# A change to a kernel

A Trainium2 kernel in raw Bass. Each change is traced through the code before it is run; then its result is given, and at the end why.

## The inputs

From the reference program:

~~~python
D_MODEL = 1024
BATCH = 1
SEQ = 256
DEPTH = 1
CHUNK = 64
N_MEM = 256
EPS = 1e-6
ROPE_THETA = 10000.0
RET_HEADS = 4
RET_DK = 64
RET_DV = 128
SWA_HEADS = 4
SWA_KV_HEADS = 2
SWA_DH = 64
SWA_WINDOW = 128
SWA_WIN_CHUNKS = SWA_WINDOW // CHUNK
MEM_HEADS = 4
MEM_DH = 64
N_EXPERTS = 32
TOP_K = 4
D_EXPERT = D_MODEL
SWIGLU_LIMIT = 7.0
SWIGLU_ALPHA = 1.702
MOE_BLOCK = 256
RET_QK_W = RET_HEADS * RET_DK
RET_V_W = RET_HEADS * RET_DV
SWA_Q_W = SWA_HEADS * SWA_DH
SWA_KV_W = SWA_KV_HEADS * SWA_DH
MEM_Q_W = MEM_HEADS * MEM_DH
MEM_KV_W = 2 * MEM_HEADS * MEM_DH
MIX_WIDTH = RET_V_W + SWA_Q_W + MEM_Q_W
IN_SPLITS = (RET_QK_W, RET_QK_W, RET_V_W, RET_V_W, SWA_Q_W, SWA_KV_W, SWA_KV_W, MEM_Q_W)
IN_WIDTH = RET_QK_W * 2 + RET_V_W * 2 + SWA_Q_W + SWA_KV_W * 2 + MEM_Q_W
kernel_name = "hybrid_retention_swa_memory_moe_block"
_drawn_inputs = setup_inputs
def setup_inputs(seed: int = 0) -> dict:
    key = jax.random.key(seed)
    ks = jax.random.split(key, 24)
    f32 = jnp.float32
    nrm = lambda k, shape, s: jax.random.normal(k, shape, f32) * s
    gain = lambda k, shape: 1.0 + 0.02 * jax.random.normal(k, shape, f32)
    x = jax.random.normal(ks[0], (BATCH, SEQ, D_MODEL), f32)
    mem = jax.random.normal(ks[1], (BATCH, N_MEM, D_MODEL), f32)
    offsets = jax.random.randint(ks[2], (BATCH, 1), 0, 64, dtype=jnp.int32) * CHUNK
    positions = (offsets + jnp.arange(SEQ, dtype=jnp.int32)[None, :]).astype(jnp.int32)
    return {
        "x": x,
        "mem": mem,
        "positions": positions,
        "g_mix": gain(ks[3], (DEPTH, D_MODEL)),
        "g_mem": gain(ks[4], (DEPTH, D_MODEL)),
        "w_in": nrm(ks[5], (DEPTH, D_MODEL, IN_WIDTH), D_MODEL ** -0.5),
        "w_mem_kv": nrm(ks[6], (DEPTH, D_MODEL, MEM_KV_W), D_MODEL ** -0.5),
        "swa_q_gain": gain(ks[7], (DEPTH, SWA_DH)),
        "swa_k_gain": gain(ks[8], (DEPTH, SWA_DH)),
        "swa_sinks": nrm(ks[9], (DEPTH, SWA_HEADS), 0.5),
        "mem_q_gain": gain(ks[10], (DEPTH, MEM_DH)),
        "mem_k_gain": gain(ks[11], (DEPTH, MEM_DH)),
        "w_out": nrm(ks[12], (DEPTH, MIX_WIDTH, D_MODEL), MIX_WIDTH ** -0.5),
        "g_ffn": gain(ks[13], (DEPTH, D_MODEL)),
        "w_router": nrm(ks[14], (DEPTH, D_MODEL, N_EXPERTS), D_MODEL ** -0.5),
        "b_router": nrm(ks[15], (DEPTH, N_EXPERTS), 0.01),
        "w_up": nrm(ks[16], (DEPTH, N_EXPERTS, D_MODEL, 2 * D_EXPERT), D_MODEL ** -0.5),
        "b_up": nrm(ks[17], (DEPTH, N_EXPERTS, 2 * D_EXPERT), 0.01),
        "w_down": nrm(ks[18], (DEPTH, N_EXPERTS, D_EXPERT, D_MODEL), D_EXPERT ** -0.5),
        "b_down": nrm(ks[19], (DEPTH, N_EXPERTS, D_MODEL), 0.01),
    }
def setup_inputs(seed=0):
    import zlib
    import numpy as np
    out = dict(_drawn_inputs(seed))
    spreads = {}
    factors = {'g_mem': 7.977,
     'swa_q_gain': 19.191,
     'swa_k_gain': 27.685,
     'swa_sinks': 8.0,
     'mem_q_gain': 6.196,
     'mem_k_gain': 5.577,
     'b_up': 36.727,
     'b_down': 42.49,
     'g_ffn': 4.505,
     'b_router': 7.242}
    for name, (base, spread) in spreads.items():
        noise = np.random.default_rng([zlib.crc32(name.encode()), seed]).standard_normal(out[name].shape)
        drawn = base * np.exp(spread * noise) if base else spread * noise
        out[name] = __import__('jax').numpy.asarray(drawn.astype(out[name].dtype))
    for name, factor in factors.items():
        out[name] = (out[name] * factor).astype(out[name].dtype)
    return out
~~~

## The kernel

This version passes the check below. Parts that the changes do not touch are left out, as marked.

~~~python
from contextlib import ExitStack
import numpy as np
import concourse.bass as bass
from concourse import mybir
P = 128
CHUNK = 64
EPS = 1e-6
ROPE_THETA = 10000.0
RET_HEADS, RET_DV = 4, 128
SWA_HEADS, SWA_KV_HEADS = 4, 2
MEM_HEADS = 4
DH = 64
TOP_K = 4
LIMIT = 7.0
ALPHA = 1.702
SCALE = DH ** -0.5
MASKED = -1e30
FAR = 1e9
GONE = 3.0e38
SLOTS = 64
RING = 12
SLOT_COLS = 4096
F32 = mybir.dt.float32
I32 = mybir.dt.int32
U32 = mybir.dt.uint32
ALU = mybir.AluOpType
ACT = mybir.ActivationFunctionType
AX_X = mybir.AxisListType.X
TWO_PI_HI = 6.28125
TWO_PI_MID = float(np.float32(np.round((2 * np.pi - TWO_PI_HI) * 2.0 ** 20) / 2.0 ** 20))
TWO_PI_LO = float(np.float32(2 * np.pi - TWO_PI_HI - TWO_PI_MID))
ROUND = 12582912.0
PI = float(np.float32(np.pi)) - 2.0 ** -22
CONST_WIDTHS = {"ident": P, "iota": SLOTS, "half": 2, "row": 18, "before": P, "inv": DH // 2, "band": 6, "dist": 3 * P}
CONST_AT = {}
CONST_COLS = 0
for _name, _width in CONST_WIDTHS.items():
    CONST_AT[_name] = (CONST_COLS, CONST_COLS + _width)
    CONST_COLS += _width
KEPT_CONSTS, EARLY_CONSTS = CONST_AT["row"][1], CONST_AT["before"][1]
ROW_WIDTHS = {"swa_q": DH, "swa_k": DH, "mem_q": DH, "mem_k": DH, "sinks": SWA_HEADS, "b_router": 32}
ROW_AT = {}
ROW_COLS = 0
for _name, _width in ROW_WIDTHS.items():
    ROW_AT[_name] = (ROW_COLS, ROW_COLS + _width)
    ROW_COLS += _width
def shape_constants(n_experts):
    c = np.zeros((P, CONST_COLS), np.float32)
    def put(name, a):
        lo, hi = CONST_AT[name]
        c[:a.shape[0], lo:hi] = a
    p = np.arange(P)
    put("ident", np.eye(P))
    dist, band = [], []
    for key0, frame0, frames in ((0, 0, 2 * P), (P, P, P)):
        m, n = key0 + p[:, None], frame0 + np.arange(frames)[None, :]
        dist.append(np.where(m // CHUNK <= n // CHUNK, np.abs(n - m), FAR))
    put("dist", np.concatenate(dist, 1))
    for frame0, keys in ((0, P), (P, 2 * P)):
        n, m = frame0 + p[:, None], np.arange(0, keys, CHUNK)[None, :]
        ahead = n // CHUNK - m // CHUNK
        band.append(np.where((ahead >= 0) & (ahead <= 1), 0.0, MASKED))
    put("band", np.concatenate(band, 1))
    inv = np.float32(ROPE_THETA) ** (-np.arange(0, DH, 2, dtype=np.float32) / np.float32(DH))
    put("inv", np.broadcast_to(inv.astype(np.float32), (P, DH // 2)))
    put("iota", np.broadcast_to(np.arange(SLOTS), (P, SLOTS)))
    put("before", p[:, None] < p[None, :])
    put("half", np.broadcast_to(np.arange(2), (P, 2)))
    pair = np.arange(18) % (n_experts // 2)
    put("row", p[:, None] % n_experts - 2.0 * pair[None, :])
    return c
def layer_kernel(nc, x, mem, x_turned, mem_turned, positions, w_mq, w_in, w_mem_kv, small_params, w_out_rows, w_router, w_moe, b_up,
                 b_down, constants, out):
    _, S, D = x.shape
    E = w_router.shape[2]
    F = b_up.shape[2] // 2
    TILES = S // P
    KD = D // P
    KF = F // P
    PAIRS = E // 2
    BLOCKS = S // SLOTS
    N = 512
    MQ_BANKS = RV_BANKS = RET_O_BANKS = (2, 7)
    MIXED_BANKS = (0, 1, 3, 4)
    HEAD_BANKS = (5, 6, 0, 1)
    RET_BANKS = (3, 2, 7, 4)
    H2_BANKS, H2_LAST = (2, 7, 5, 6), 3
    ROUTE_BANKS = (2, 5)
    FIRST_GATHER_BANKS, GATHER_BANKS = (6, 7), (1, 3)
    DOWN_BANKS, TURN_BANKS, BACK_BANK = (0, 2), (0, 1), 2
    RESULT_BANKS = (4, 5, 6, 7)
    assert (S, D, F, E) == (256, 1024, 1024, P // 4) and mem.shape[1] == S
    MIX_CHUNKS = 8
    UP_CHUNKS = KD
    DOWN_CHUNKS = KF // 2
    PAIR_CHUNKS = UP_CHUNKS + DOWN_CHUNKS
    TWOS = PAIR_CHUNKS // 2
    assert RING == PAIR_CHUNKS
    HALVED, SINGLES = 3, 10
    TWO_LOADS = [int(sum(3 if j < HALVED else 2 if j < SINGLES else 1.5 for j in (2 * d, 2 * d + 1))) for d in range(TWOS)]
    FIRST_PIECES = (0, 1, 2, 4, KD)
    GAIN_COLS = 3 * KD
    with ExitStack() as ctx:
        def sb(name, shape, dt=F32):
            return ctx.enter_context(nc.sbuf_tensor(name, shape, dt))
        def sem(name):
            return ctx.enter_context(nc.semaphore(name))
        psum = ctx.enter_context(nc.psum_tensor("psum", [P, 8, N], F32))
        everything = sb("everything", [P, RING * SLOT_COLS + 7896])
        count_i = everything[0:1, RING * SLOT_COLS + 7895:].bitcast(I32)
        ring = everything[:, 0:RING * SLOT_COLS].rearrange("p (s c) -> p s c", s=RING)
        at = [RING * SLOT_COLS]
        def carve(cols):
            at[0] += cols
            assert at[0] < everything.shape[1]
            return everything[:, at[0] - cols:at[0]]
        def tiles(a, t=TILES):
            return a.rearrange("p (t n) -> p t n", t=t)
        def taken(slot, *widths):
            at, parts = slot * SLOT_COLS, []
            for n in widths:
                parts.append(everything[:, at:at + n])
                at += n
            assert at <= (slot + 1) * SLOT_COLS
            return parts
        norm_gain = carve(GAIN_COLS)
        xy = carve(TILES * D).rearrange("p (t d) -> p t d", t=TILES)
        const = carve(KEPT_CONSTS)
        bup_rows = carve(N)
        gatesT = tiles(carve(TILES * P))
        gates = tiles(carve(TILES * E))
        place = tiles(carve(TILES * (BLOCKS * E + 2)))
        whose = carve(P)
        rs_ffn = carve(TILES)
        sel_and_gated = carve(2 * TILES * P)
        sel, gated = (tiles(a) for a in (sel_and_gated[:, 0:TILES * P], sel_and_gated[:, TILES * P:]))
        back = tiles(carve(TILES * P))
        expert_start = at[0]
        XT_cols, actT_cols, Y, sig = carve(KD * P), carve(KF * P), carve(D), carve(N)
        XT, actT = (a.rearrange("p (k s) -> p k s", k=KD) for a in (XT_cols, actT_cols))
        glu, lin = Y[:, 0:N], Y[:, N:2 * N]
        def borrowed(buffer, *widths):
            at, parts = 0, []
            for n in widths:
                parts.append(buffer[:, at:at + n])
                at += n
            assert at <= buffer.shape[1]
            return parts
        angle, cos2, sin2, cosr, sinr, pos_f = borrowed(XT_cols, 4 * TILES * (DH // 2), *[TILES * DH] * 4, TILES)
        angle = angle.rearrange("p (a t n) -> p a t n", a=4, t=TILES)
        cos2, sin2, cosr, sinr = (tiles(a) for a in (cos2, sin2, cosr, sinr))
        pos_i = pos_f.bitcast(I32)
        wr, param, router = borrowed(actT_cols, KD * E, ROW_COLS, TILES * E * 5 + SLOTS)
        wr = wr.rearrange("p (k e) -> p k e", k=KD)
        logits, chosen, spared, powers, spots = (tiles(router[:, i * TILES * E:(i + 1) * TILES * E]) for i in range(5))
        iota_one = router[:, TILES * E * 5:]
        ones, before, small, late_const = borrowed(Y, P, P, 224, CONST_COLS - EARLY_CONSTS)
        dist = late_const[:, CONST_AT["dist"][0] - EARLY_CONSTS:]
        swa_gain, = borrowed(sig, 6 * DH)
        swa_gain = swa_gain.rearrange("p (h d) -> p h d", h=6)
        w_mq_sb, mem_sb = taken(0, KD * 256, TILES * D)
        w_mq_sb = w_mq_sb.rearrange("p (k n) -> p k n", k=KD)
        mem_sb = mem_sb.rearrange("p (t d) -> p t d", t=TILES)
        w_group = [everything[:, n * SLOT_COLS:(n + 1) * SLOT_COLS] for n in (1, 2, 3, 9)]
        w_mem = everything[:, 10 * SLOT_COLS:11 * SLOT_COLS]
        memP, mqT, mkT, sqT, mk = taken(4, 2048, 512, 512, 512, 512)
        memT_cols, mv, decay = taken(5, KD * S, 512, RET_HEADS * 3 * P)
        rv, retP_cols, rqk, rkT = taken(6, 1024, RET_HEADS * 3 * P, 1024, 512)
        swaP, sv, sqk = taken(7, SWA_HEADS * 3 * P, 256, 768)
        rg, tmpA, tmpB, mq = taken(8, 1024, 1024, 1024, 512)
        catT, hT_cols = taken(11, 2048, KD * S)
        hT_and_gains = everything[:, 12 * SLOT_COLS - KD * S:12 * SLOT_COLS + GAIN_COLS]
        turns = rg[:, 512:512 + 2 * TILES * (DH // 2)].rearrange("p (a t n) -> p a t n", a=2, t=TILES)
        rope_r = tiles(retP_cols[:, 0:1024])
        retP, decay = (a.rearrange("p (h n) -> p h n", h=RET_HEADS) for a in (retP_cols, decay))
        rqT = mq.rearrange("p (g n) -> p g n", g=2)
        rkT, sqT, mqT, mkT = (a.rearrange("p (g n) -> p g n", g=2) for a in (rkT, sqT, mqT, mkT))
        rope_s = tiles(swaP[:, 0:768])
        swaP = swaP.rearrange("p (h n) -> p h n", h=SWA_HEADS)
        swaPT = hT_cols[:, 0:SWA_HEADS * 3 * P].rearrange("p (h n) -> p h n", h=SWA_HEADS)
        memP = memP.rearrange("p (h t n) -> p h t n", h=MEM_HEADS, t=TILES)
        memT, hT, catT = (a.rearrange("p (k n) -> p k n", k=KD) for a in (memT_cols, hT_cols, catT))
        memPT = memT.rearrange("p (h b) n -> p h b n", b=2)
        mk, mv, rv, rqk, sv, sqk, rg, mq = (tiles(a) for a in (mk, mv, rv, rqk, sv, sqk, rg, mq))
        skT = tmpB[:, 768:1024]
        w_group_sb = [a.rearrange("p (k n) -> p k n", k=KD) for a in w_group]
        w_mem_sb = w_mem.rearrange("p (k n) -> p k n", k=KD)
        w_out = (w_group[3], w_mem)
        w_out_sb = [a.rearrange("p (k n) -> p k n", k=KD) for a in w_out]
        slots = [ring[:, s, :] for s in range(RING)]
        two_slots = [ring[:, s:s + 2, :].rearrange("p s c -> p (s c)") for s in range(0, RING, 2)]
        used = [0]
        def cols(n):
            used[0] += n
            assert used[0] <= small.shape[1]
            return small[:, used[0] - n:used[0]]
        ss_mem, rs_mem = cols(TILES), cols(TILES)
        ss_x, rs_x = cols(TILES), cols(TILES)
        ss_mk, rs_mk = cols(8), cols(8)
        ss_mq, rs_mq = cols(8), cols(8)
        ss_s, rs_s = cols(12), cols(12)
        ss_ret, rs_ret = cols(8), cols(8)
        ss_half, ss_ffn = cols(4), cols(TILES)
        mem_max, mem_neg, mem_sum, mem_inv = cols(8), cols(8), cols(8), cols(8)
        swa_max, swa_neg, swa_sum, swa_sink, swa_inv = cols(8), cols(8), cols(8), cols(8), cols(8)
        minus_half = cols(16)
        posf = cols(TILES)
        top_v = cols(16).rearrange("p (t j) -> p t j", t=TILES)
        top_neg, top_sum, top_inv = cols(TILES), cols(TILES), cols(TILES)
        top_g = cols(8).rearrange("p (t j) -> p t j", t=TILES)
        count_f = cols(1)
        def constant(name):
            lo, hi = CONST_AT[name]
            return const[:, lo:hi] if hi <= KEPT_CONSTS else late_const[:, lo - EARLY_CONSTS:hi - EARLY_CONSTS]
        def parameter(name):
            lo, hi = ROW_AT[name]
            return param[:, lo:hi]
        ident = constant("ident")
        ones_ready = sem("ones_ready")
        const_in, x_in, mem_in = (
            sem("const_in"), [sem("x_in0"), sem("x_in1")], [sem("mem_in0"), sem("mem_in1")])
        pos_in, params_in, router_in = sem("pos_in"), sem("params_in"), sem("router_in")
        xT_in, memT_in = [sem(f"xT_in{i}") for i in range(len(FIRST_PIECES) - 1)], sem("memT_in")
        swa_w_in = [sem(f"swa_w_in{i}") for i in range(len(FIRST_PIECES) - 1)]
        bup_in, bdown_in, out_written = sem("bup_in"), sem("bdown_in"), sem("out_written")
        w_mq_in, w_mem_in = sem("w_mq_in"), sem("w_mem_in")
        w_group_in, w_out_in = [sem(f"w_group_in{n}") for n in range(3)], [sem(f"w_out_in{n}") for n in range(2)]
        two_in = [sem(f"two_in{d}") for d in range(TWOS)]
        fifth_in, seventh_in, ninth_in, tenth_half_in = (
            sem("fifth_in"), sem("seventh_in"), sem("ninth_in"), sem("tenth_half_in"))
        quarters_in = [sem(f"quarter_in{i}") for i in range(4)]
        half_used = sem("half_used")
        slot_used = sem("slot_used")
        dve_step, pool_step = sem("dve_step"), sem("pool_step")
        squares = {n: sem(f"squares_{n}") for n in ("mem", "x", "mk", "mq", "swa", "ret", "ffn")}
        sums = {n: sem(f"sums_{n}") for n in ("mk", "mq", "swa", "ret")}
        rstd = {n: sem(f"rstd_{n}") for n in ("mem", "x", "mk", "mq", "swa", "ret", "ffn")}
        angles_ready, trig_ready, decay_ready = sem("angles_ready"), sem("trig_ready"), sem("decay_ready")
        rotation_ready = sem("rotation_ready")
        memT_ready, hT_ready = sem("memT_ready"), sem("hT_ready")
        mkv_done, mv_ready, mk_ready = sem("mkv_done"), sem("mv_ready"), sem("mk_ready")
# ... lines 242 to 250 left out
        swa_scored, swa_max_ready, swa_exp, swaP_ready = (
            sem("swa_scored"), sem("swa_max_ready"), sem("swa_exp"), sem("swaP_ready"))
        ret_scored, retP_ready = sem("ret_scored"), sem("retP_ready")
        memP_turned, memPT_ready = sem("memP_turned"), sem("memPT_ready")
        swaP_turned, swaPT_ready = sem("swaP_turned"), sem("swaPT_ready")
        mem_read, swa_read, ret_read = sem("mem_read"), sem("swa_read"), sem("ret_read")
        cat_mem, cat_swa, ret_gated, ret_turned, cat_ret = (
            sem("cat_mem"), sem("cat_swa"), sem("ret_gated"), sem("ret_turned"), sem("cat_ret"))
# ... lines 259 to 276 left out
        def pair_used(q):
            return q * PAIR_CHUNKS + (MIX_CHUNKS + PAIR_CHUNKS)
        block = ctx.enter_context(nc.Block())
        def overflowing(eng):
            eng.wait_ge(count_ready, 1)
            return eng.value_load(count_i[0:1, 0:1], min_val=0, max_val=S) > SLOTS
        def further_blocks(eng, pair):
            with eng.Fori(0, BLOCKS - 1) as b:
                with eng.Fori(0, PAIRS) as p:
                    pair(b * PAIRS + p, p)
        def x_piece(i):
            return slice((KD - FIRST_PIECES[i + 1]) * S, (KD - FIRST_PIECES[i]) * S + (0 if i else GAIN_COLS))
        @block.sync
        def _(sp):
# ... lines 291 to 310 left out
            def two_chunks(idx):
                return w_moe[bass.ds(idx, 1)].rearrange("o r c -> (o r) c")
            def chunk(n):
                return w_moe[n // 2, :, n % 2 * SLOT_COLS:(n % 2 + 1) * SLOT_COLS]
            def first_chunk(j):
                sp.dma_start(slots[j], chunk(j)).then_inc(two_in[j // 2], 16)
# ... lines 317 to 327 left out
            first_chunk(5)
            sp.wait_ge(ret_read, TILES)
            first_chunk(6)
            sp.wait_ge(swa_read, 1)
# ... lines 332 to 340 left out
            def wait_used(q, j):
                sp.wait_ge(slot_used, q * PAIR_CHUNKS + (MIX_CHUNKS - PAIR_CHUNKS + j + 1))
            def credit(d):
                for arrived in ((), (), (fifth_in,), (seventh_in,), (ninth_in,), (tenth_half_in, *quarters_in))[d]:
                    sp.sem_inc(arrived, 16)
# ... lines 346 to 362 left out
            def pair(q, p):
                for d in range(TWOS):
                    wait_used(q, 2 * d + 1)
                    sp.dma_start(two_slots[d], two_chunks(p * TWOS + d)).then_inc(two_in[d], 16)
                    credit(d)
            def pair_before_last():
                q = PAIRS - 2
                for d in range(TWOS - 1):
                    wait_used(q, 2 * d + 1)
                    sp.dma_start(two_slots[d], two_chunks(q * TWOS + d)).then_inc(two_in[d], 16)
                    credit(d)
                for j, done in ((PAIR_CHUNKS - 2, two_in[TWOS - 1]), (PAIR_CHUNKS - 1, quarters_in[0])):
                    wait_used(q, j)
                    sp.dma_start(slots[j], chunk(q * PAIR_CHUNKS + j)).then_inc(done, 16)
                for arrived in (tenth_half_in, *quarters_in[1:]):
                    sp.sem_inc(arrived, 16)
# ... lines 379 to 392 left out
            def store_result():
                for n in range(2):
                    for t in range(TILES):
                        sp.wait_ge(y_added, 2 * n + t + 1)
                        sp.dma_start(out[0, t * P:(t + 1) * P, n * N:(n + 1) * N], xy[:, t, n * N:(n + 1) * N]
                                     ).then_inc(out_written, 16)
# ... lines 399 to 412 left out
            def step(ins):
                count[0] += 1
                ins.then_inc(pool_step, 1)
                pool.wait_ge(pool_step, count[0])
            nc.gpsimd.memset(ones, 1.0).then_inc(ones_ready, 1)
            step(nc.gpsimd.memset(minus_half, -0.5))
            def root(name, summed, done, ss, rs, width):
                n = ss.shape[1]
                pool.wait_ge(summed, done)
                step(nc.gpsimd.tensor_scalar(ss, ss, 1.0 / width, EPS, ALU.mult, ALU.add))
                nc.gpsimd.tensor_tensor(rs, ss, minus_half[:, 0:n], ALU.pow).then_inc(rstd[name], 1)
# ... lines 424 to 440 left out
        def _(act):
            act.dma_start(hT_and_gains[:, x_piece(0)], x_turned[:, x_piece(0)]).then_inc(xT_in[0], 16)
            def row_squares(name, src, ss, arrived, other):
                for t in range(TILES):
                    act.wait_ge(arrived[t], 16)
                    if t > 0:
                        act.wait_ge(squares[name], t)
                    nc.scalar.activation(other, src[:, t], ACT.Square, accum_out=ss[:, t:t + 1]
                                         ).then_inc(squares[name], 1)
# ... lines 450 to 465 left out
            act.wait_ge(const_in, 16 * 3)
            for h in range(RET_HEADS):
                nc.scalar.activation(decay[:, h], dist, ACT.Exp,
                                     scale=float(np.log1p(-(2.0 ** (-5.0 - h))))).then_inc(decay_ready, 1)
# ... lines 470 to 482 left out
            def take_rv(t):
                act.wait_ge(rv_done, t + 1)
                nc.scalar.activation(rv[:, t], psum[:, RV_BANKS[t]], ACT.Copy, scale=rs_x[:, t:t + 1]
                                     ).then_inc(rv_ready, 1)
            take_rv(0)
# ... lines 488 to 493 left out
            def gate_sigmoid(t):
                act.wait_ge(rg_done, t + 1)
                nc.scalar.activation(rg[:, t], psum[:, 3 + t], ACT.Sigmoid, scale=rs_x[:, t:t + 1]).then_inc(rg_sig, 1)
# ... lines 497 to 522 left out
            for t in range(TILES):
                act.wait_ge(ret_read, t + 1)
                nc.scalar.activation(tmpA[:, t * N:(t + 1) * N], psum[:, RET_O_BANKS[t]], ACT.Square
                                     ).then_inc(squares["ret"], 1)
            for h in range(SWA_HEADS):
# ... lines 528 to 541 left out
            def square_half(c):
                n, t = c // 2, c % 2
                act.wait_ge(x2_ready, c + 1)
                if n == 1:
                    act.wait_ge(squares["ffn"], t + 1)
                spare = XT_cols[:, t * N:(t + 1) * N]
                nc.scalar.activation(spare, xy[:, t, n * N:(n + 1) * N], ACT.Square, accum_out=ss_half[:, c:c + 1]
                                     ).then_inc(squares["ffn"], 1)
# ... lines 550 to 558 left out
            nc.scalar.activation(gatesT[0:E], psum[0:E, 4, 0:256].rearrange("p (t n) -> p t n", t=TILES), ACT.Copy
                                 ).then_inc(gatesT_ready, 1)
            def pair(q, bdown=False):
                for i in range(2):
                    act.wait_ge(glu_ready, 2 * q + (i + 1))
# ... lines 564 to 583 left out
            pair(0)
            pair(1, bdown=True)
            with act.Fori(2, PAIRS) as q:
                pair(q)
# ... lines 588 to 590 left out
        def _(dve):
            V = nc.vector
            count = [0]
            def step(ins):
                count[0] += 1
                ins.then_inc(dve_step, 1)
                dve.wait_ge(dve_step, count[0])
            def turned_gain(dst, src, gain0, k0, kn, n):
                g = norm_gain[:, gain0 + k0:gain0 + k0 + kn].unsqueeze(2).to_broadcast([P, kn, n])
                return V.tensor_tensor(dst, src.rearrange("p (k n) -> p k n", k=kn), g, ALU.mult)
# ... lines 601 to 632 left out
            def heads(a, n):
                return a.rearrange("p (h d) -> p h d", h=n)
            def per_head(a, n, width=DH):
                return a.unsqueeze(2).to_broadcast([P, n, width])
            def over_heads(a, n):
                return a.unsqueeze(1).to_broadcast([P, n, a.shape[1]])
            def head_sums(name, src, ss, done, n):
                dve.wait_ge(squares[name], done)
                V.tensor_reduce(ss, heads(src, n), AX_X, ALU.add).then_inc(sums[name], 1)
            def normed(dst, src, rs, row_rs, n):
                step(V.tensor_scalar(rs, rs, row_rs, None, ALU.mult))
                return V.tensor_tensor(heads(dst, n), heads(src, n), per_head(rs, n), ALU.mult)
# ... lines 645 to 657 left out
            def rotate(dst, src, swapped, cos, sin, n):
                src, dst, swapped = heads(src, n), heads(dst, n), heads(swapped, n)
                for lo, hi in ((0, 32), (32, 64)):
                    last = V.tensor_tensor(swapped[:, :, lo:hi], src[:, :, 32 - lo:64 - lo],
                                           over_heads(sin[:, lo:hi], n), ALU.mult)
                step(last)
                step(V.tensor_tensor(dst, src, over_heads(cos, n), ALU.mult))
                return V.tensor_tensor(dst, dst, swapped, ALU.add)
# ... lines 666 to 683 left out
            def gate(t):
                dve.wait_ge(rg_sig, t + 1)
                V.scalar_tensor_tensor(out=rg[:, t], in0=psum[:, 3 + t], scalar=rs_x[:, t:t + 1], in1=rg[:, t],
                                       op0=ALU.mult, op1=ALU.mult).then_inc(rg_ready, 1)
# ... lines 688 to 700 left out
            def by_chunk(a):
                return a.rearrange("p (c m) -> p c m", m=CHUNK)
            for h in range(SWA_HEADS):
# ... lines 704 to 709 left out
                V.tensor_scalar(swa_neg[:, 2 * h:2 * h + 2], swa_max[:, 2 * h:2 * h + 2],
                                parameter("sinks")[:, h:h + 1], -1.0, ALU.max, ALU.mult).then_inc(swa_max_ready, 1)
            dve.wait_ge(decay_ready, RET_HEADS)
            for h in range(RET_HEADS):
                if h == 2:
                    gate(1)
                dve.wait_ge(ret_scored, h + 1)
                V.scalar_tensor_tensor(out=retP[:, h], in0=psum[:, RET_BANKS[h], 0:3 * P], scalar=SCALE,
                                       in1=decay[:, h], op0=ALU.mult, op1=ALU.mult).then_inc(retP_ready, 1)
            for h in range(SWA_HEADS):
                dve.wait_ge(swa_exp, 4 * h + 4)
# ... lines 721 to 728 left out
            for t in range(TILES):
                dve.wait_ge(rstd["ret"], t + 1)
                o = tmpB[:, t * N:(t + 1) * N]
                step(V.tensor_tensor(heads(o, 4), heads(psum[:, RET_O_BANKS[t]], 4),
                                     per_head(rs_ret[:, 4 * t:4 * t + 4], 4, RET_DV), ALU.mult))
                V.tensor_tensor(o, o, rg[:, t], ALU.mult).then_inc(ret_gated, 1)
            def add_mixed(c):
                n, t = c // 2, c % 2
                dve.wait_ge(mixed, c + 1)
                parts = ((0, N, x2_ready),) if c < 3 else ((0, N // 2, x2_half), (N // 2, N, x2_ready))
                for lo, hi, ready in parts:
                    part = xy[:, t, n * N + lo:n * N + hi]
                    V.tensor_tensor(part, psum[:, MIXED_BANKS[c], lo:hi], part, ALU.add).then_inc(ready, 1)
# ... lines 742 to 754 left out
            def choose(t):
                dve.wait_ge(routed, t + 1)
                dve.wait_ge(rstd["ffn"], t + 1)
                step(V.scalar_tensor_tensor(out=logits[:, t], in0=psum[:, ROUTE_BANKS[t], 0:E], scalar=rs_ffn[:, t:t + 1],
                                            in1=parameter("b_router"), op0=ALU.mult, op1=ALU.add))
                step(V.max(top_v[:, t], logits[:, t]))
                step(V.memset(top_v[:, t, TOP_K:], GONE))
                step(V.match_replace(spared[:, t], top_v[:, t], logits[:, t], -GONE))
                V.tensor_scalar(chosen[:, t], spared[:, t], -GONE, None, ALU.is_equal).then_inc(chosen_ready, 1)
                V.tensor_scalar(top_neg[:, t:t + 1], top_v[:, t, 0:1], -1.0, None, ALU.mult).then_inc(top_ready, 1)
            def weigh(t):
                dve.wait_ge(top_exp, t + 1)
                step(V.reciprocal(top_inv[:, t:t + 1], top_sum[:, t:t + 1]))
                V.scalar_tensor_tensor(out=gates[:, t], in0=powers[:, t], scalar=top_inv[:, t:t + 1], in1=chosen[:, t],
                                       op0=ALU.mult, op1=ALU.mult).then_inc(gates_ready, 1)
            def build_whose(p):
                V.tensor_scalar(whose.rearrange("p (e s) -> p e s", e=2),
                                constant("half").unsqueeze(2).to_broadcast([P, 2, SLOTS]), constant("row")[:, bass.ds(p, 1)], None,
                                ALU.is_equal).then_inc(whose_ready, 1)
            def place_and_select(t):
                dve.wait_ge(placed, t + 1)
                step(V.scalar_tensor_tensor(out=spots[:, t], in0=psum[:, ROUTE_BANKS[t], 64:64 + E], scalar=1.0,
                                            in1=chosen[:, t], op0=ALU.add, op1=ALU.mult))
                for e in range(2):
                    last = V.tensor_scalar(sel[:, t, e * SLOTS:(e + 1) * SLOTS], iota_one, spots[:, t, e:e + 1],
                                           rs_ffn[:, t:t + 1], ALU.is_equal, ALU.mult)
                last.then_inc((sel_first, sel_ready)[t], 1)
# ... lines 782 to 797 left out
            def build_sel(q):
                for t in range(TILES):
                    for e in range(2):
                        last = V.tensor_scalar(sel[:, t, e * SLOTS:(e + 1) * SLOTS], constant("iota"),
                                               place[:, t, bass.ds(2 * q + e, 1)], rs_ffn[:, t:t + 1],
                                               ALU.is_equal, ALU.mult)
                last.then_inc(sel_ready, 1)
            def build_gated(q, p):
                for t in range(TILES):
                    for e in range(2):
                        last = V.tensor_scalar(gated[:, t, e * SLOTS:(e + 1) * SLOTS], constant("iota"),
                                               place[:, t, bass.ds(2 * q + e, 1)], gates[:, t, bass.ds(2 * p + e, 1)],
                                               ALU.is_equal, ALU.mult)
                last.then_inc(gated_ready, 1)
            def take_gathered(q, i, banks=GATHER_BANKS):
                dve.wait_ge(gathered, 2 * q + (i + 1))
                turned_gain(XT[:, 4 * i:4 * i + 4], psum[:, banks[i]], 2 * KD, 4 * i, 4, P).then_inc(xt_ready, 1)
            for b in range(BLOCKS):
                last = V.tensor_scalar(place[:, :, b * E:(b + 1) * E], spots, -1.0 - b * SLOTS, None, ALU.add)
            step(last)
            weigh(1)
            dve.wait_ge(gathered, 1)
            turned_gain(XT[:, 0:2], psum[:, 6, 0:2 * P], 2 * KD, 0, 2, P).then_inc(xt_first, 1)
            turned_gain(XT[:, 2:4], psum[:, 6, 2 * P:4 * P], 2 * KD, 2, 2, P).then_inc(xt_ready, 1)
            dve.wait_ge(counted, 1)
            step(V.tensor_reduce(count_f, psum[:, 4, 256:256 + E], AX_X, ALU.max))
            V.tensor_copy(count_i, count_f[0:1]).then_inc(count_ready, 1)
            take_gathered(0, 1, FIRST_GATHER_BANKS)
            def pair(q, p, first=False):
                if not first:
                    for i in range(2):
                        take_gathered(q, i)
                build_sel(q + 1)
                if not first:
                    dve.wait_ge(back_ready, q)
                build_gated(q, p)
                for i in range(2):
                    dve.wait_ge(up_done, 4 * q + (2 * i + 1))
                    V.tensor_scalar(glu, psum[:, i], LIMIT, None, ALU.min).then_inc(glu_ready, 1)
                    dve.wait_ge(up_done, 4 * q + (2 * i + 2))
                    V.tensor_scalar(lin, psum[:, 2 + i], LIMIT, -LIMIT, ALU.min, ALU.max).then_inc(up_read, 1)
                    dve.wait_ge(up_read, 2 * q + (i + 1))
                    V.scalar_tensor_tensor(out=lin, in0=lin, scalar=1.0, in1=glu, op0=ALU.add, op1=ALU.mult
                                           ).then_inc(lin1_ready, 1)
                    dve.wait_ge(lin1_ready, 2 * q + (i + 1))
                    dve.wait_ge(sig_ready, 2 * q + (i + 1))
                    V.tensor_tensor(sig, lin, sig, ALU.mult).then_inc(act_ready, 1)
                    if i == 0:
                        dve.wait_ge(act_ready, 2 * q + 1)
                        dve.wait_ge(biased, q + 1)
                        build_whose(p + 1)
            def add_result(done):
                for c in range(4):
                    n, t = c // 2, c % 2
                    dve.wait_ge(combined, done - 3 + c)
                    part = xy[:, t, n * N:(n + 1) * N]
                    V.tensor_tensor(part, psum[:, RESULT_BANKS[c]], part, ALU.add).then_inc(y_added, 1)
            pair(0, 0, first=True)
            with dve.Fori(1, PAIRS) as q:
                pair(q, q)
            with dve.If(overflowing(dve)):
                further_blocks(dve, lambda r, p: pair(r + PAIRS, p))
                add_result(4 * BLOCKS * PAIRS)
            with dve.Else():
                add_result(4 * PAIRS)
        @block.tensor
        def _(pe):
            def turn(dst, src):
                n = src.shape[0]
                return pe.transpose(dst, src, ident[0:n, 0:n])
            for i, k in enumerate(reversed(range(KD))):
                if i in FIRST_PIECES:
                    pe.wait_ge(swa_w_in[FIRST_PIECES.index(i)], 16)
                pe.wait_ge(hT_ready, i + 1)
                for t in range(TILES):
                    mm = pe.matmul(psum[:, t], hT[:, k, t * P:(t + 1) * P], w_group_sb[3][:, k],
                                   start=i == 0, stop=i == KD - 1)
                    if i == KD - 1:
                        mm.then_inc(swa_done, 1)
            pe.wait_ge(w_mq_in, 16)
            for t in range(TILES):
                for k in range(KD):
                    mm = pe.matmul(psum[:, MQ_BANKS[t], 0:256], hT[:, k, t * P:(t + 1) * P], w_mq_sb[:, k],
                                   start=k == 0, stop=k == KD - 1)
                mm.then_inc(mq_done, 1)
            pe.wait_ge(w_mem_in, 16)
            for t in range(TILES):
                for k in range(KD):
                    if t == 0:
                        pe.wait_ge(memT_ready, k + 1)
                    mm = pe.matmul(psum[:, 5 + t], memT[:, k, t * P:(t + 1) * P], w_mem_sb[:, k],
                                   start=k == 0, stop=k == KD - 1)
                mm.then_inc(mkv_done, 1)
            def project(n, t, b, done, steps=range(KD), used=0):
                pe.wait_ge(w_group_in[n], 16)
                for k in steps:
                    mm = pe.matmul(psum[:, b], hT[:, k, t * P:(t + 1) * P], w_group_sb[n][:, k],
                                   start=k == 0, stop=k == KD - 1)
                    if used and k == steps[0]:
                        mm.then_inc(slot_used, used)
                if k == KD - 1:
                    mm.then_inc(done, 1)
            project(0, 0, 3, rqk_done, used=3)
            project(0, 1, 4, rqk_done)
            pe.wait_ge(mq_ready, 1)
            project(1, 0, RV_BANKS[0], rv_done, used=1)
            def turn_heads(src, b, groups, done):
                for g in range(groups):
                    for t in range(TILES):
                        c = g * 256 + t * P
                        mm = turn(psum[:, b, c:c + P], src(t, g))
                mm.then_inc(done, 1)
            pe.wait_ge(const_in, 16 * 3)
            pe.wait_ge(mk_ready, 2)
            pe.wait_ge(mv_ready, 2)
            turn_heads(lambda t, g: mk[:, t, g * P:(g + 1) * P], 5, 2, turnedA)
            turn_heads(lambda t, g: mq[:, t, g * P:(g + 1) * P], 6, 2, turnedA)
            pe.wait_ge(swa_qk_ready, 2)
            pe.wait_ge(sv_ready, 2)
            turn_heads(lambda t, g: sqk[:, t, g * P:(g + 1) * P], 0, 2, turnedA)
            turn_heads(lambda t, g: sqk[:, t, 256:384], 1, 1, turnedA)
            pe.wait_ge(mq_ready, 2)
            project(1, 1, RV_BANKS[1], rv_done, range(4))
            pe.wait_ge(turnsA_ready, 4)
            for g in range(MEM_HEADS // 2):
                for t in range(TILES):
                    for h in (2 * g, 2 * g + 1):
                        r = DH * (h % 2)
                        mm = pe.matmul(psum[:, HEAD_BANKS[h], t * 256:(t + 1) * 256], mqT[r:r + DH, g, t * P:(t + 1) * P],
                                       mkT[r:r + DH, g, :], start=True, stop=True)
                        if t == TILES - 1:
                            mm.then_inc(mem_scored, 1)
            project(1, 1, RV_BANKS[1], rv_done, range(4, KD))
            pe.wait_ge(rqk_ready, 1)
            project(2, 0, 3, rg_done, used=1)
            pe.wait_ge(rqk_ready, 2)
            pe.wait_ge(rv_ready, 2)
            turn_heads(lambda t, g: rqk[:, t, g * P:(g + 1) * P], 2, 2, turnedB)
            turn_heads(lambda t, g: rqk[:, t, (2 + g) * P:(3 + g) * P], 7, 2, turnedB)
            pe.wait_ge(mem_exp, 2 * MEM_HEADS)
            for g in range(2):
                for t in range(TILES):
                    for h in (g, g + 2):
                        r = DH * (h // 2)
                        mm = pe.matmul(psum[:, HEAD_BANKS[h], t * P:(2 * t + 1) * P],
                                       sqT[r:r + DH, g, t * P:(t + 1) * P], skT[r:r + DH, 0:(t + 1) * P],
                                       start=True, stop=True)
                        if t == TILES - 1:
                            mm.then_inc(swa_scored, 1)
            project(2, 1, 4, rg_done)
            def score_ret(g):
                for b in range(2):
                    for h in (2 * g, 2 * g + 1):
                        r = DH * (h % 2)
                        if h == 3 and b == 0:
                            pe.wait_ge(rg_ready, 2)
                        mm = pe.matmul(psum[:, RET_BANKS[h], b * 256:256 + b * P], rkT[r:r + DH, g, b * P:(b + 1) * P],
                                       rqT[r:r + DH, g, b * P:2 * P], start=True, stop=True)
                        if b == 1:
                            mm.then_inc(ret_scored, 1)
                        elif h == 0:
                            mm.then_inc(slot_used, 1)
            pe.wait_ge(turnsB_ready, 2)
            pe.wait_ge(rg_ready, 1)
            score_ret(0)
            for h in range(MEM_HEADS):
                pe.wait_ge(memP_ready, 2 * h + 2)
                pe.wait_ge(swa_max_ready, h + 1)
                for b in range(2):
                    for t in range(TILES):
                        c = b * 256 + t * P
                        mm = turn(psum[:, HEAD_BANKS[h], c:c + P], memP[:, h, t, b * P:(b + 1) * P])
                mm.then_inc(memP_turned, 1)
            score_ret(1)
            pe.wait_ge(retP_ready, 4)
            for h in range(RET_HEADS):
                mm = pe.matmul(psum[:, RET_O_BANKS[0], h * P:(h + 1) * P], retP[:, h, 0:P], rv[:, 0, h * P:(h + 1) * P],
                               start=True, stop=True)
            mm.then_inc(ret_read, 1)
            for h in range(RET_HEADS):
                pe.matmul(psum[:, RET_O_BANKS[1], h * P:(h + 1) * P], retP[:, h, P:2 * P], rv[:, 0, h * P:(h + 1) * P],
                          start=True, stop=False)
                mm = pe.matmul(psum[:, RET_O_BANKS[1], h * P:(h + 1) * P], retP[:, h, 2 * P:3 * P],
                               rv[:, 1, h * P:(h + 1) * P], start=False, stop=True)
            mm.then_inc(ret_read, 1)
            for g in range(2):
                pe.wait_ge(memPT_ready, 2 * g + 2)
                for b in range(2):
                    for r in range(2):
                        h = 2 * g + r
                        mm = pe.matmul(psum[r * DH:(r + 1) * DH, 3, g * 256:(g + 1) * 256], mv[:, b, h * DH:(h + 1) * DH],
                                       memPT[:, h, b], start=b == 0, stop=b == 1)
            mm.then_inc(mem_read, 1)
            for h in range(SWA_HEADS):
                pe.wait_ge(swaP_ready, 2 * h + 2)
                pe.wait_ge(memPT_ready, h + 1)
                for c in range(3):
                    mm = turn(psum[:, HEAD_BANKS[h], c * P:(c + 1) * P], swaP[:, h, c * P:(c + 1) * P])
                mm.then_inc(swaP_turned, 1)
            for g in range(2):
                pe.wait_ge(swaPT_ready, 2 * g + 2)
                for c, (t, b) in enumerate(((0, 0), (1, 0), (1, 1))):
                    for r in range(2):
                        h = 2 * g + r
                        first = g * 256 + t * P
                        mm = pe.matmul(psum[r * DH:(r + 1) * DH, 4, first:first + P], sv[:, b, g * DH:(g + 1) * DH],
                                       swaPT[:, h, c * P:(c + 1) * P], start=b == 0, stop=b == t)
            mm.then_inc(swa_read, 1)
            def mix(c, steps):
                n, t = c // 2, c % 2
                for i in steps:
                    k = (6, 7, 4, 5, 0, 1, 2, 3)[i]
                    if i == 4 and n == 0:
                        pe.wait_ge(cat_ret, t + 1)
                    mm = pe.matmul(psum[:, MIXED_BANKS[c]], catT[:, k, t * P:(t + 1) * P],
                                   w_out_sb[n][:, k], start=i == 0, stop=i == KD - 1)
                if i == KD - 1:
                    mm.then_inc(mixed, 1)
            def turn_h2(c):
                i, t = c // 2, c % 2
                if c == 3:
                    pe.wait_ge(x2_half, 1)
                else:
                    pe.wait_ge(x2_ready, c + 1)
                for k in range(4):
                    first = (4 * i + k) * P
                    bank, col = (H2_LAST, k - 2) if c == 3 and k >= 2 else (H2_BANKS[c], k)
                    if c == 3 and k == 2:
                        pe.wait_ge(x2_ready, c + 1)
                    mm = turn(psum[:, bank, col * P:(col + 1) * P], xy[:, t, first:first + P])
                    if k == 0 and c in (1, 3):
                        mm.then_inc(slot_used, 1)
                    elif c == 3 and k == 1:
                        mm.then_inc(h2_half, 1)
                mm.then_inc(h2_turned, 1)
            def route(t, steps=range(KD)):
                for k in steps:
                    if t == 1 and k == 4:
                        pe.wait_ge(h2T_half, 1)
                    elif k % 4 == 0 or (t == 1 and k == 6):
                        pe.wait_ge(h2T_ready, 2 * (k // 4) + t + 1)
                    mm = pe.matmul(psum[:, ROUTE_BANKS[t], 0:E], hT[:, k, t * P:(t + 1) * P], wr[:, k],
                                   start=k == 0, stop=k == KD - 1)
                if k == KD - 1:
                    mm.then_inc(routed, 1)
            def count(t):
                pe.wait_ge(chosen_ready, t + 1)
                here = psum[:, ROUTE_BANKS[t], 64:64 + E]
                mm = pe.matmul(here, before, chosen[:, t], start=True, stop=t == 0)
                if t == 1:
                    mm = pe.matmul(here, ones, chosen[:, 0], start=False, stop=True)
                mm.then_inc(placed, 1)
            pe.wait_ge(ones_ready, 1)
            pe.wait_ge(swaPT_ready, 4)
            pe.wait_ge(w_out_in[0], 16)
            pe.wait_ge(cat_mem, 1)
            mix(0, range(2))
            for t in range(TILES):
                pe.wait_ge(ret_gated, t + 1)
                for h in range(RET_HEADS):
                    c = t * N + h * P
                    mm = turn(psum[:, 5 + t, h * P:(h + 1) * P], tmpB[:, c:c + P])
                mm.then_inc(ret_turned, 1)
            pe.wait_ge(cat_swa, 1)
            pe.wait_ge(router_in, 16)
            mix(0, range(2, 8))
            mix(1, range(8))
            pe.wait_ge(w_out_in[1], 16)
            turn_h2(0)
            mix(2, range(2))
            turn_h2(1)
            mix(2, range(2, 8))
            mix(3, range(2))
            turn_h2(2)
            mix(3, range(2, 5))
            route(0)
            mix(3, range(5, 7))
            count(0)
            mix(3, range(7, 8))
            route(1, range(2))
            turn_h2(3)
            route(1, range(2, KD))
            def bias(p, banks, start=False):
                for n in banks:
                    rows = slice(n * E, (n + 1) * E)
                    mm = pe.matmul(psum[:, n], whose[rows, :], bup_rows[rows, :], start=start, stop=False,
                                   skip_group_check=True)
                return mm
            def gather(q, ks=range(KD), banks=GATHER_BANKS):
                pe.wait_ge(sel_ready, q + 1)
                for k in ks:
                    c = (k % 4) * P
                    for t in range(TILES):
                        mm = pe.matmul(psum[:, banks[k // 4], c:c + P], xy[:, t, k * P:(k + 1) * P], sel[:, t],
                                       start=t == 0, stop=t == TILES - 1)
                    if k % 4 == 3:
                        mm.then_inc(gathered, 1)
            def gather_first(t, ks):
                pe.wait_ge((sel_first, sel_ready)[t], 1)
                for k in ks:
                    c = (k % 4) * P
                    mm = pe.matmul(psum[:, FIRST_GATHER_BANKS[k // 4], c:c + P], xy[:, t, k * P:(k + 1) * P], sel[:, t],
                                   start=t == 0 and k == ks[0], stop=t == 1, skip_group_check=True)
                if t == 1:
                    mm.then_inc(gathered, 1)
            gather_first(0, range(KD // 2))
            count(1)
            pe.wait_ge(bup_in, 16 * 4)
            pe.wait_ge(whose_ready, 1)
            bias(0, (0, 2), start=True)
            gather_first(1, range(KD // 2))
            pe.matmul(psum[:, 4, 256:256 + E], ones, chosen[:, 0], start=True, stop=False)
            pe.matmul(psum[:, 4, 256:256 + E], ones, chosen[:, 1], start=False, stop=True).then_inc(counted, 1)
            def turn_gates():
                pe.wait_ge(count_ready, 1)
                pe.wait_ge(gates_ready, TILES)
                for t in range(TILES):
                    mm = turn(psum[0:E, 4, t * P:(t + 1) * P], gates[:, t])
                mm.then_inc(gates_turned, 1)
            def combine(q, cs=range(4), start=False):
                pe.wait_ge(back_ready, q + 1)
                for c in cs:
                    n, t = c // 2, c % 2
                    pe.wait_ge(y_ready, 2 * q + (n + 1))
                    pe.matmul(psum[:, RESULT_BANKS[c]], back[:, t], Y[:, n * N:(n + 1) * N], start=start, stop=False,
                              skip_group_check=True).then_inc(combined, 1)
            def combine_bdown(cs):
                pe.wait_ge(gatesT_ready, 1)
                pe.wait_ge(bdown_in, 16)
                for c in cs:
                    n, t = c // 2, c % 2
                    mm = pe.matmul(psum[:, RESULT_BANKS[c]], gatesT[0:E, t], Y[0:E, n * N:(n + 1) * N], start=False, stop=False,
                                   skip_group_check=True)
                if c == 3:
                    mm.then_inc(bdown_used, 1)
            def turn_act(q, i):
                pe.wait_ge(act_ready, 2 * q + (i + 1))
                for k in range(4):
                    mm = turn(psum[:, TURN_BANKS[i], k * P:(k + 1) * P], sig[:, k * P:(k + 1) * P])
                mm.then_inc(act_turned, 1)
            def wait_chunk(q, j, first):
                if first:
                    if j % 2 == 0:
                        pe.wait_ge(two_in[j // 2], 32)
                    return
                arrived = (*(two_in[j // 2] if j % 2 == 0 else None for j in range(5)), fifth_in, two_in[3], seventh_in,
                           two_in[4], ninth_in, two_in[5], None)[j]
                if arrived is not None:
                    pe.wait_ge(arrived, q * 16 + 16 * (TWO_LOADS[j // 2] - 1 if j % 2 == 0 else 0))
            def pair(q, p, first=False, second=False, own=False):
                half = UP_CHUNKS // 2
                for j in range(UP_CHUNKS):
# ... lines 1150 to 1168 left out
                    if j == half - 1 and first:
                        bias(0, (1, 3), start=True).then_inc(biased, 1)
                    elif j == half - 1:
                        pe.wait_ge(whose_ready, q + 1)
# ... lines 1173 to 1185 left out
                    for i in range(2):
                        k = 2 * (j % half) + i
                        for part in range(2):
                            bank = j // half + 2 * part
                            for e in range(2):
                                r = e * SLOTS
                                column = e * 2 * N + part * N
                                mm = pe.matmul(psum[r:r + SLOTS, bank], XT[:, k, r:r + SLOTS],
                                               weights[i][:, column:column + N], start=k == 0 and not first,
                                               stop=k == KD - 1, skip_group_check=True)
                                if j == half and i + part + e == 0:
                                    mm.then_inc(slot_used, 1)
# ... lines 1198 to 1235 left out
                if own:
                    combine(q)
            pair(0, 0, first=True)
            pair(1, 1, second=True)
            overflow = overflowing(pe)
            with pe.Fori(2, PAIRS) as q:
                pair(q, q)
            combine(PAIRS - 1)
            with pe.If(overflow):
                further_blocks(pe, lambda r, p: pair(r + PAIRS, p, own=True))
def by_rows(w):
    k, n = w.shape[0] // P, w.shape[1]
    return w.reshape(k, P, n).transpose(1, 0, 2).reshape(P, k * n)
def up_chunks(w):
    e, d, n = w.shape
    w = w.reshape(e // 2, 2, d // (2 * P), 2, P, 2, 2, n // 4).transpose(0, 6, 2, 4, 3, 1, 5, 7)
    return w.reshape(e // 2, d // P, P, 2 * n)
def down_chunks(w):
    e, f, n = w.shape
    w = w.reshape(e // 2, 2, f // (2 * P), 2, P, 2, n // 2).transpose(0, 2, 4, 3, 5, 1, 6)
    return w.reshape(e // 2, f // (2 * P), P, 4 * n)
def in_order(up, down):
    chunks = np.concatenate([up, down], 1)
    a, j, r, c = chunks.shape
    return chunks.reshape(a * j // 2, 2, r, c).transpose(0, 2, 1, 3).reshape(a * j // 2, r, 2 * c)
def turned_rows(x):
    n, d = x.shape
    return x.reshape(n, d // P, P).transpose(2, 1, 0)
def kernel(**inputs):
    import concourse.bacc as bacc
    from concourse.bass_utils import run_bass_kernel_spmd
    nc = bacc.Bacc("TRN2", target_bir_lowering=False, num_devices=1, dynamic_dma_scratch_size=1024)
    a = {name: np.asarray(value) for name, value in inputs.items()}
    gains = [a[name].reshape(-1, P) for name in ("g_mix", "g_mem", "g_ffn")]
# ... lines 1270 to 1283 left out
    args = [nc.dram_tensor(f"in_{name}", a.shape, mybir.dt.from_np(a.dtype), kind="ExternalInput").ap()
            for name, a in arrays.items()]
    out = nc.dram_tensor("out_0", arrays["x"].shape, F32, kind="ExternalOutput").ap()
# ... lines 1287 to 1290 left out
~~~

## The check

Each version is built for the chip and then run in the instruction-level simulator with its race detector on. The run must end, and the outputs must be finite and agree with the reference within bounds. A version can fail by a data race, a semaphore race, a deadlock, NaN or inf, wrong values, a read of memory that it has not written, or a refusal by the build. The simulator fills memory that was never written with NaN and refuses most reads of bytes that still belong to an earlier tile.

## Change 1, to the kernel above

~~~diff
--- before.py
+++ after.py
@@ -969,16 +969,18 @@
                         mm = turn(psum[:, HEAD_BANKS[h], c:c + P], memP[:, h, t, b * P:(b + 1) * P])
                 mm.then_inc(memP_turned, 1)
             score_ret(1)
-            pe.wait_ge(retP_ready, 4)
-            for h in range(RET_HEADS):
-                mm = pe.matmul(psum[:, RET_O_BANKS[0], h * P:(h + 1) * P], retP[:, h, 0:P], rv[:, 0, h * P:(h + 1) * P],
-                               start=True, stop=True)
-            mm.then_inc(ret_read, 1)
-            for h in range(RET_HEADS):
-                pe.matmul(psum[:, RET_O_BANKS[1], h * P:(h + 1) * P], retP[:, h, P:2 * P], rv[:, 0, h * P:(h + 1) * P],
-                          start=True, stop=False)
-                mm = pe.matmul(psum[:, RET_O_BANKS[1], h * P:(h + 1) * P], retP[:, h, 2 * P:3 * P],
-                               rv[:, 1, h * P:(h + 1) * P], start=False, stop=True)
+            for g in range(2):
+                pe.wait_ge(retP_ready, 2 * g + 2)
+                for h in (2 * g, 2 * g + 1):
+                    mm = pe.matmul(psum[:, RET_O_BANKS[0], h * P:(h + 1) * P], retP[:, h, 0:P], rv[:, 0, h * P:(h + 1) * P],
+                                   start=True, stop=True)
+                if g == 1:
+                    mm.then_inc(ret_read, 1)
+                for h in (2 * g, 2 * g + 1):
+                    pe.matmul(psum[:, RET_O_BANKS[1], h * P:(h + 1) * P], retP[:, h, P:2 * P], rv[:, 0, h * P:(h + 1) * P],
+                              start=True, stop=False)
+                    mm = pe.matmul(psum[:, RET_O_BANKS[1], h * P:(h + 1) * P], retP[:, h, 2 * P:3 * P],
+                                   rv[:, 1, h * P:(h + 1) * P], start=False, stop=True)
             mm.then_inc(ret_read, 1)
             for g in range(2):
                 pe.wait_ge(memPT_ready, 2 * g + 2)
~~~

### Trace

1. The diff has one hunk, in the `pe` stream directly after `score_ret(1)`.
 - The single `pe.wait_ge(retP_ready, 4)` becomes `pe.wait_ge(retP_ready, 2 * g + 2)` inside `for g in range(2)`.
 - The loop that writes bank `RET_O_BANKS[0]` for four heads is cut into heads 0 and 1, then heads 2 and 3. Its `ret_read` increment is kept only for `g == 1`.
 - The loop that writes bank `RET_O_BANKS[1]` is cut the same way, and its final `ret_read` increment stays after the loop.
 - Buffers touched: `retP`, `rv` and PSUM banks 2 and 7. Semaphores touched: `retP_ready` and `ret_read`. No shape, slice or allocation changes.

2. The `ret_read` counts. The first increment sits on `mm` under `if g == 1`, which is then the bank 2 matmul of head 3. The second, after the loop, sits on the last bank 7 matmul of head 3. The total is still 2. ScalarE waits `ret_read >= t + 1` and reads `psum[:, RET_O_BANKS[t]]`. At value 1 all four column groups of bank 2 are written, because matmuls complete in program order, as the Trainium skill's TensorE page states. At value 2 bank 7 is complete as well. `sp.wait_ge(ret_read, TILES)` needs 2 and receives it. These counts hold.

3. Accumulation flags in bank 7. For each head the pair is `start=True, stop=False`, then `start=False, stop=True` on the same columns, back to back. A later head's `start=True` clears the written bits of the whole bank, but by then the earlier head's sum is finished. The order of heads within bank 7 is still 0, 1, 2, 3. No group is left open across another group's start, so the accumulation itself is sound.

4. Operands. `retP[:, h]` for heads 0 and 1 is written by the first two VectorE trips, whose increments bring `retP_ready` to 2. `g = 0` reads only those heads, and `g = 1` reads heads 2 and 3 after value 4. `rv[:, 0]` and `rv[:, 1]` are covered by the earlier `pe.wait_ge(rv_ready, 2)` in the same stream. Every operand is ready when it is read.

5. Destinations. The removed wait for 4 guarded more than operands. `RET_BANKS = (3, 2, 7, 4)` holds the scores: head 0 in bank 3, head 1 in bank 2, head 2 in bank 7, head 3 in bank 4. `RET_O_BANKS = (2, 7)` holds the outputs. The output banks are therefore the score banks of heads 1 and 2. VectorE consumes the scores with `in0=psum[:, RET_BANKS[h], 0:3 * P]`, followed by `.then_inc(retP_ready, 1)`.
 - Bank 2 at `g = 0`: head 1's scores are consumed by the second trip, so `retP_ready >= 2` covers the new write.
 - Bank 7 at `g = 0`: head 2's scores are consumed by the third trip, whose increment brings `retP_ready` to 3. The wait asks only for 2.

6. Does something else order the bank 7 write after VectorE's third trip? TensorE in order:
 - `score_ret(1)`, with g=1, issues b=0 head 2 into bank 7 columns 0 to 255. It then waits `rg_ready >= 2` and issues b=0 head 3 into bank 4.
 - b=1 head 2 writes bank 7 columns 256 to 383 and raises `ret_scored` to 3. b=1 head 3 raises it to 4.
 - The new loop follows: wait `retP_ready >= 2`, two bank 2 matmuls, then for head 0 a `start=True` matmul into bank 7 columns 0 to 127 and an accumulating one, then head 1 into columns 128 to 255.

 VectorE in order:
 - Trips 0 and 1 raise `retP_ready` to 2.
 - At `h == 2`, `gate(1)` raises `rg_ready`. Then `dve.wait_ge(ret_scored, 3)` passes, and the third trip reads bank 7 columns 0 to 383.

 The `rg_ready` wait shows only that `gate(1)` is done, which comes before the third trip. The `slot_used` increment and the `memP_ready` and `swa_max_ready` waits sit before `score_ret(1)`, so none of them can show that a read enabled by `score_ret(1)` has finished. Nothing between `ret_scored` reaching 3 and the bank 7 write depends on `retP_ready` 3.

7. The timing by hand. When `ret_scored` reaches 3, VectorE may start its 384-column read of bank 7. By then TensorE's wait for 2 is normally already met: trips 0 and 1 precede `gate(1)` in VectorE's stream, and `gate(1)` was itself waited for. TensorE goes through one score matmul and two bank 2 matmuls of 128 columns each, then enters bank 7. The VectorE read covers 384 fp32 columns from PSUM at about one per cycle, about 400 ns plus a fixed cost. The write of columns 0 to 255 can land during that read, or before it. The bytes overlap on all 128 partitions: columns 0 to 255 are written while 0 to 383 are being read. The Trainium skill's PSUM page also says that a TensorE write and a VectorE read of one bank and quadrant at the same time raise a collision that the chip does not arbitrate.

8. Trip `g = 1`. The wait for 4 covers the reads of banks 7 and 4, so heads 2 and 3 are safe. The later writes to bank 3 (`mem_read`) and bank 4 (`swa_read`) follow this wait in the same stream, so they keep the cover they had against the score reads.

9. Can the run stop before the race? VectorE reaches trips 2 and 3 without needing `ret_read`, and their `ret_scored` increments precede the changed loop, so `retP_ready` reaches 4. No cycle is formed. The build sees the same instruction forms with the same slices.

10. Weighing. One fault stands: the `g = 0` matmuls into bank 7 have no order against VectorE's read of head 2's scores in that bank. Overwritten scores would also corrupt `retP` for head 2, giving wrong values, but the unordered pair is met first with the race detector on, and it exists on every schedule. The forecast is a data race on PSUM bank 7.

Verdict before the run: it fails with a data race (chance of passing: 3 in 100).

### Result

The version failed with a data race.

~~~text
PsumBankConflict: PSUM bank conflict (core 0): DVE READ(psum) and the earlier PE WRITE(psum) both use PSUM bank 7, partitions 0-31, and nothing orders them: the earlier instruction is PE instruction #164 and engine DVE is only synchronized with PE instructions through #157.
Prior Instruction I-1592 :  PE Matmult out=[dt.float32@psum_set+3712:[[4096, 128], [1, 128]]] in=[dt.float32@everything_set+25216:[[57048, 128], [1, 128]], dt.float32@everything_set+26240:[[57048, 128], [1, 128]]] start_tensor_calc=False stop_tensor_calc=True tile_size=(128, 128) tile_position=(0, 0) 
Current Instruction I-901 : DVE TensorScalarPtr wait:S[ret_scored]>=3 out=[dt.float32@everything_set+26368:[[57048, 128], [1, 384]]] in=[dt.float32@psum_set+3584:[[4096, 128], [1, 384]], 0.125, dt.float32@everything_set+23808:[[57048, 128], [1, 384]]] op0=AluOpType.mult reverse0=False op1=AluOpType.mult reverse1=False apply_transpose=False is_tensor_scalar_addr=False is_scalar_tensor_tensor=True is_tensor_tensor_scan=False negate_second_output=False  update:S[retP_ready]++1
~~~

## Trying a fix

Steps 5 and 6 found this. PE #164 writes offset 3712, bank 7 columns 128 to 255: head 1's closing output matmul. DVE's read at 3584 takes head 2's scores after `ret_scored` 3, synchronized only through PE #157. Bank 7 needs `retP_ready` 3 at `g = 0`.

~~~diff
--- before.py
+++ after.py
@@ -977,4 +977,5 @@
                 if g == 1:
                     mm.then_inc(ret_read, 1)
+                pe.wait_ge(retP_ready, g + 3)
                 for h in (2 * g, 2 * g + 1):
                     pe.matmul(psum[:, RET_O_BANKS[1], h * P:(h + 1) * P], retP[:, h, P:2 * P], rv[:, 0, h * P:(h + 1) * P],
~~~

The added wait asks for 3 before the first bank 7 output and for 4 at `g = 1`, which is already met there. VectorE reaches 3 without `ret_read`, so no cycle forms. Bank 2 still needs only 2, so the split by head pairs stays. Both `ret_read` increments keep their places, and no accumulation group in bank 7 straddles another's start. The remaining risk is an order in left-out lines that rested on the old single wait. Chance of passing: 94 in 100.

The patched version passed the check.

The run confirms that ordering the bank 7 outputs after VectorE's third trip removes the conflict, and that no left-out line needed more; it was not run on a chip. The patch cures the fault with the order that bank 7 needs. It keeps the early bank 2 outputs of heads 0 and 1, and gives up the overlap of their bank 7 outputs with the read of head 2's scores.

## Why change 1 failed

The rule that decides comes from the code and the message: a TensorE write into a bank must be ordered after VectorE's read of the scores in that bank, whichever head they belong to.

Before the change, `pe.wait_ge(retP_ready, 4)` supplied this order for both output banks. The hazard is real on a chip too: by the PSUM page such overlapping accesses collide without arbitration, and a write that lands first destroys the scores.

The trace in hindsight. The forecast before the run of change 1 was right. Step 5 decided it by setting the score banks beside the output banks, and step 6 closed the remaining way out through `rg_ready`. Both hold, and neither rested on left-out lines.

The message agrees with step 6's order: from the matmul that brings `ret_scored` to 3, #157, seven matmuls lead to #164, namely head 3's last score, two into bank 2, two for head 0 and two for head 1.

Step 7 left open whether the write lands during the read or before it; in the simulator's run the message calls the write the earlier instruction. The second effect in step 10, corrupted scores, was not seen by itself, since the run stopped at the conflict; the patched version passed the check of values.

To carry over. When a wait for all heads is split into waits per group, check the banks the group writes as well as the operands it reads: list which later heads' scores still sit in those banks and which semaphore value shows they have been read.
